# A change to a kernel

A Trainium2 kernel in Tile. Each change is traced through the code before it is run; then its result is given, and at the end why.

## The inputs

From the reference program:

~~~python
D_MODEL = 1024
BATCH = 1
SEQ = 512
DEPTH = 1
POOL_WINDOWS = (2, 4, 8, 16)
POOL_GROUPS = len(POOL_WINDOWS)
POOL_WIDTH = D_MODEL
POOL_GROUP = POOL_WIDTH // POOL_GROUPS
SGU_CHUNK = 128
SGU_WIDTH = D_MODEL
SGU_HEADS = 8
SGU_HEAD_DIM = SGU_WIDTH // SGU_HEADS
N_BRANCHES = 2
IN_WIDTH = POOL_WIDTH + 2 * SGU_WIDTH + N_BRANCHES * D_MODEL
D_FF = 2816
CONV_WIDTH = 3
PLE_DIM = 256
EPS = 1e-6
DEPTH_2 = 2
N_MIXERS = 2
A_HEADS = 16
A_KV_HEADS = 2
A_HEAD_DIM = 64
WINDOW = 128
BLOCK = 128
NUM_BUCKETS = 32
MAX_DISTANCE = 128
B_HEADS = 16
Q_LORA = 256
KV_LORA = 128
QK_NOPE = 64
QK_ROPE = 32
V_DIM = 64
ROPE_BASE = 10000.0
NEG = -1e30
N_A_LAYERS = (DEPTH_2 + 1) // 2
N_B_LAYERS = DEPTH_2 // 2
A_IN_COLS = (A_HEADS + 2 * A_KV_HEADS) * A_HEAD_DIM
B_IN_COLS = Q_LORA + KV_LORA + QK_ROPE
_drawn_inputs = setup_inputs
def setup_inputs(seed=0):
    out = dict(first_inputs(seed))
    for name, value in second_inputs(seed + 1).items():
        if name != "x":
            out[name + "_2"] = value
    return out
def setup_inputs(seed=0):
    import zlib
    import numpy as np
    out = dict(_drawn_inputs(seed))
    spreads = {}
    factors = {'sgu_norm': 8.0,
     'b_spatial': 3.188,
     'conv_b': 3.411,
     'ple_norm': 6.614,
     'a_q_gain_2': 6.822,
     'a_k_gain_2': 6.367,
     'a_sinks_2': 3.137,
     'b_q_norm_2': 8.0,
     'b_kv_norm_2': 5.158,
     'b_q_gain_2': 8.0,
     'b_k_gain_2': 7.998}
    for name, (base, spread) in spreads.items():
        noise = np.random.default_rng([zlib.crc32(name.encode()), seed]).standard_normal(out[name].shape)
        drawn = base * np.exp(spread * noise) if base else spread * noise
        out[name] = __import__('jax').numpy.asarray(drawn.astype(out[name].dtype))
    for name, factor in factors.items():
        out[name] = (out[name] * factor).astype(out[name].dtype)
    return out
~~~

## The kernel

This version passes the check below. Parts that the changes do not touch are left out, as marked.

~~~python
from contextlib import ExitStack
import fractions
import math
import numpy as np
import concourse.bass as bass
import concourse.tile as tile
from concourse import mybir
F32 = mybir.dt.float32
F32R = mybir.dt.float32r
BF16 = mybir.dt.bfloat16
I32 = mybir.dt.int32
AF = mybir.ActivationFunctionType
ALU = mybir.AluOpType
AX = mybir.AxisListType
PSUM = bass.MemoryType.PSUM
DRAM = bass.MemoryType.DRAM
P = 128
S = 512
D = 1024
KD = D // P
DFF = 2816
KF = DFF // P
EPS = 1e-6
WINDOWS = (2, 4, 8, 16)
NEG = -1e30
CH = 1024
AHEAD = 3
FW = 528
NPS = 4
WINDOW = 3413.0
LAG_A = 2
LAG_B = 2
INV_2PI = 159154943091895335768883763372514362034459645740456448747667344
TURN = []
# ... lines 35 to 38 left out
def _blocks(w, ks, c0, c1):
    return [w[k * P:(k + 1) * P, c0:c1] for k in ks]
def _cat(parts):
    return np.concatenate(parts, axis=1)
def pack_mixer(a):
    w = a["w_in"][0]
    out = []
    def proj(c0):
        out.append(_cat(_blocks(w, range(KD), c0, c0 + P)))
    def pool(g):
        wp = a["w_pool"][0][g]
        out.append(_cat([b for m in range(2) for b in _blocks(wp, range(2), m * P, (m + 1) * P)]))
    for g in range(4):
# ... lines 52 to 54 left out
        if g:
            pool(g - 1)
    pool(3)
    for j in range(KD):
        out.append(_cat(_blocks(a["w_branch_a"][0], range(KD), j * P, (j + 1) * P)))
# ... lines 60 to 74 left out
def pack_up_down(wa, wb, wd):
    out = []
    def pair(j):
        for w in (wa, wb):
            out.append(_cat(_blocks(w, range(KD), j * P, (j + 1) * P)))
    def down(half):
        bl = [b for m in range(KD) for b in _blocks(wd, range(half * 11, half * 11 + 11), m * P, (m + 1) * P)]
        for i in range(0, len(bl), 8):
            out.append(_cat(bl[i:i + 8]))
    for j in range(12):
# ... lines 85 to 90 left out
def pack_conv(a):
    w = a["w_up"][0]
    return pack_up_down(w[:, :DFF], w[:, DFF:], a["w_down"][0])
def pack_ple(a):
    out = []
    for j in range(KD):
        out.append(_cat(_blocks(a["w_ple"][0], range(2), j * P, (j + 1) * P)))
        out.append(_cat(_blocks(a["w_ple_gate"][0], range(KD), j * P, (j + 1) * P)))
    return out
def pack_ffn(which, i):
    def f(a):
        return pack_up_down(a[f"ffn{which}_wg_2"][i], a[f"ffn{which}_wu_2"][i], a[f"ffn{which}_wd_2"][i])
    return f
def pack_out(w):
    return [_cat(_blocks(w, range(4 * half, 4 * half + 4), j * P, (j + 1) * P)) for half in range(2) for j in range(KD)]
def pack_attn_a(a):
    w = a["a_w_in_2"][0]
    out = []
    for kk in range(2):
        out.append(_cat(_blocks(w, range(4 * kk, 4 * kk + 4), 1024, 1280)))
    wq = w[:, :1024].reshape(D, 2, 8, 64).transpose(0, 2, 1, 3).reshape(D, 1024)
    for c0 in range(0, 1024, 256):
        for kk in range(2):
            out.append(_cat(_blocks(wq, range(4 * kk, 4 * kk + 4), c0, c0 + 256)))
    wo = a["a_w_out_2"][0].reshape(2, 8, 64, D).transpose(1, 0, 2, 3).reshape(D, D)
    return out + pack_out(wo)
def pack_attn_b(a):
    w = a["b_w_in_2"][0]
    out = []
    for m in range(3):
        out.append(_cat(_blocks(w, range(KD), m * P, (m + 1) * P)))
    out.append(_cat(_blocks(w, range(KD), 384, 416)))
    for g in range(4):
        out.append(_cat(_blocks(a["b_w_uq_2"][0], range(2), g * 384, (g + 1) * 384)))
        out.append(_cat(_blocks(a["b_w_ukv_2"][0], range(1), g * 512, (g + 1) * 512)))
    return out + pack_out(a["b_w_out_2"][0])
def _cols(v):
    return np.ascontiguousarray(v.reshape(-1, P).T)
def _rows(v):
    return np.broadcast_to(v.reshape(1, -1), (P, v.size))
def pack_vecs(a):
# ... lines 132 to 159 left out
    off, n = {}, 0
    for k, v in parts.items():
        off[k] = n
        n += v.shape[1]
    return off, _cat(list(parts.values()))
def pack_consts():
# ... lines 166 to 170 left out
    parts = {
        "id": np.eye(P, dtype=np.float32),
        "ma": np.where((rel >= 0) & (rel < P), 0.0, NEG).astype(np.float32),
        "tri": (r[None, :] >= r[:, None]).astype(np.float32),
        "mb": np.where(r[None, :] <= r[:, None], 0.0, NEG).astype(np.float32),
        "th": np.tile(th, 4).reshape(P, 1),
# ... lines 177 to 180 left out
    off, n = {}, 0
    for k, v in parts.items():
        off[k] = n
        n += v.shape[1]
# ... lines 185 to 204 left out
class View:
    def __init__(self, base, shape, dtype, steps):
        self.base, self.shape, self.dtype, self.steps = base, shape, dtype, steps
    def _then(self, shape, name, *args, dtype=None, **kw):
        return View(self.base, list(shape), dtype or self.dtype, self.steps + [(name, args, kw)])
    def __getitem__(self, idx):
        ix = idx if isinstance(idx, tuple) else (idx,)
        shape = []
        for i, n in enumerate(self.shape):
            if i >= len(ix):
                shape.append(n)
            elif isinstance(ix[i], slice):
                shape.append(len(range(*ix[i].indices(n))))
        return self._then(shape, "__getitem__", idx)
    def bitcast(self, dt):
        return self._then(self.shape, "bitcast", dt, dtype=dt)
    def unsqueeze(self, d):
        return self._then(self.shape[:d] + [1] + self.shape[d:], "unsqueeze", d)
    def to_broadcast(self, shape):
        return self._then(shape, "to_broadcast", list(shape))
    def rearrange(self, pattern, **sizes):
        left, right = pattern.split("->")
        def terms(side):
            out, cur = [], None
            for w in side.replace("(", " ( ").replace(")", " ) ").split():
                if w == "(":
                    cur = []
                elif w == ")":
                    out.append(cur)
                    cur = None
                elif cur is None:
                    out.append([w])
                else:
                    cur.append(w)
            return out
        size = dict(sizes)
        for group, n in zip(terms(left), self.shape):
            known = math.prod(size.get(w, 1) for w in group)
            for w in group:
                size.setdefault(w, n // known)
        shape = [math.prod(size[w] for w in group) for group in terms(right)]
        return self._then(shape, "rearrange", pattern, **sizes)
    def real(self):
        r = self.base.real()
        for name, args, kw in self.steps:
            r = getattr(r, name)(*args, **kw)
        return r
class LazyTile(View):
    def __init__(self, pool, shape, dtype, name, tag, bufs):
        View.__init__(self, self, list(shape), dtype, [])
        self.pool, self.name, self.bufs = pool, name, bufs
        self.slot = (id(pool), tag)
        self.tile = None
        self.written, self.read = [], []
        self.left = 0
    def real(self):
        if self.tile is None:
            self.tile = self.pool.pool.tile(self.shape, self.dtype, name=self.name, tag=self.slot[1], bufs=self.bufs)
        return self.tile
class LazyPool:
    def __init__(self, pool, bufs, space):
        self.pool, self.bufs = pool, bufs
        self.pool_psum, self.is_dram = space == PSUM, space == DRAM
    def tile(self, shape, dtype, name, tag=None, bufs=None):
        return LazyTile(self, shape, dtype, name, tag or name, bufs or self.bufs)
class Instr:
    __slots__ = ("eng", "name", "args", "kw", "deps", "outs", "tiles", "cost", "lat", "new", "table", "n", "after",
                 "ready", "bytes", "key", "rows")
class Engine:
    def __init__(self, order, name):
        self.order, self.name = order, name
    def __getattr__(self, method):
        return lambda *a, **k: self.order.add(self.name, method, a, k)
class Order:
    LAT = 150.0
    TABLES = {AF.Gelu: "g", AF.Silu: "s", AF.Sin: "s", AF.Sigmoid: "d", AF.Exp: "e"}
    def __init__(self, nc):
        self.nc = nc
        self.ops = []
        self.bias = 0
        self.trace = None
        for e in ("tensor", "vector", "scalar", "gpsimd", "sync"):
            setattr(self, e, Engine(self, e))
    @staticmethod
    def _size(v):
        return math.prod(v.shape[1:])
    def _cost(self, o):
        kw, a = o.kw, o.args
        if o.name == "dma_start":
            return 60.0
        if o.eng == "tensor":
            if o.name == "transpose":
                return 107.0
            n = math.prod(kw["rhs"].shape[1:])
            dt = kw["rhs"].dtype
            if dt == F32R:
                return max(n / 2.4 + 0.5, 56.0)
            return 4 * (n / 2.4 + 2.5) if dt == F32 else max(n / 2.4 + 2.5, 27.0)
        out = kw["out"] if "out" in kw else a[0]
        src = kw.get("in_", kw.get("in0", out))
        n = max(self._size(out), self._size(src))
        psum = any(isinstance(v, View) and v.base.pool.pool_psum for v in list(kw.values()) + list(a))
        if o.eng == "scalar":
            extra = sum(isinstance(kw.get(k), View) for k in ("scale", "bias", "accum_out"))
            return n / 1.2 + 95 + 93 * extra
        if o.eng == "vector":
            if o.name == "memset":
                return 20.0
            if o.name == "reciprocal":
                return 6.3 * n + 70
            fast = o.name in ("tensor_copy", "tensor_scalar") and not psum
            return n / (1.92 if fast else 0.96) + 70
        if o.name == "memset":
            return 50.0
        return (3.4 if o.name == "tensor_copy" else 2.24) * n + 80
    def add(self, eng, name, args, kw):
        o = Instr()
        o.eng, o.name, o.args, o.kw = eng, name, args, kw
        o.n = len(self.ops)
        o.key = o.n + self.bias
        vals = list(args) + list(kw.values())
        outs = [kw[k] for k in ("out", "accum_out") if isinstance(kw.get(k), View)]
        if "out" not in kw and args and isinstance(args[0], View):
            outs.append(args[0])
        deps, o.new, o.tiles = set(), [], []
        bases = {}
        for v in vals:
            if isinstance(v, View):
                bases[id(v.base)] = v.base
        wr = {id(v.base) for v in outs}
        for i, b in bases.items():
            o.tiles.append(b)
            b.left += 1
            if not b.written and i in wr and not b.read:
                o.new.append(b)
            deps.update(b.written)
            if i in wr:
                deps.update(b.read)
                if b.pool.is_dram:
                    deps.difference_update(b.written)
                    b.written.append(o)
                else:
                    b.written, b.read = [o], []
            else:
                b.read.append(o)
        o.deps = deps
        o.table = self.TABLES.get(kw.get("func")) if eng == "scalar" else None
        o.cost = self._cost(o)
        o.rows = kw["rhs"].shape[0] / P if "rhs" in kw else 1.0
        o.bytes = 0
        if name == "dma_start":
            v = kw["out"] if isinstance(kw["out"], View) else kw["in_"]
            o.bytes = 4 * math.prod(v.shape)
        self.ops.append(o)
        return o
    def arrange(self):
        import heapq
        count, uses = {}, {}
        after = [[] for _ in self.ops]
        for o in self.ops:
            count[o.n] = len(o.deps)
            o.ready = 0.0
            for d in o.deps:
                after[d.n].append(o)
            for b in o.new:
                uses.setdefault(b.slot, []).append((o.key, b))
        fifo = {k: [b for _, b in sorted(v, key=lambda z: z[0])] for k, v in uses.items()}
        head = {k: 0 for k in fifo}
        free = {k: v[0].bufs for k, v in fifo.items()}
        engines = ("tensor", "vector", "scalar", "gpsimd", "sync")
        wait = {e: [] for e in engines}
        able = {e: [] for e in engines}
        clock = {e: 0.0 for e in engines}
        table, dma = None, 0.0
        warm, busy, window = False, 0.0, 0.0
        done = []
        events = []
        for o in self.ops:
            if not count[o.n]:
                heapq.heappush(wait[o.eng], (0.0, o.key, o.n))
        now, out = 0.0, []
        def fits(o):
            need = {}
            for b in o.new:
                need[b.slot] = need.get(b.slot, 0) + 1
            for k, c in need.items():
                if free[k] < c or any(b not in o.new for b in fifo[k][head[k]:head[k] + c]):
                    return False
            return True
        while len(out) < len(self.ops):
            progress = False
            while events and events[0][0] <= now:
                _, n, kind = heapq.heappop(events)
                progress = True
                for b in self.ops[n].tiles:
                    b.left -= 1
                    if not b.left:
                        free[b.slot] = free.get(b.slot, 0) + 1
            for e in engines:
                if clock[e] > now:
                    continue
                while wait[e] and wait[e][0][0] <= now:
                    _, k, n = heapq.heappop(wait[e])
                    heapq.heappush(able[e], (k, n))
                if not able[e]:
                    continue
                held, pick = [], None
                while able[e] and len(held) < 64:
                    k, n = heapq.heappop(able[e])
                    o = self.ops[n]
                    if (not o.new or fits(o)) and (e != "scalar" or o.table is None or o.table == table
                                                   or not any(self.ops[m].table is not None for _, m in held)):
                        if pick is None or (o.table == table and k < pick[0] + 150):
                            if pick is not None:
                                held.append(pick)
                            pick = (k, n)
                            if e != "scalar" or o.table is None or o.table == table:
                                break
                            continue
                    held.append((k, n))
                for h in held:
                    heapq.heappush(able[e], h)
                if pick is None:
                    continue
                o = self.ops[pick[1]]
                for b in o.new:
                    free[b.slot] -= 1
                    head[b.slot] += 1
                c = o.cost
                if e == "tensor":
                    while now >= window + WINDOW:
                        warm = busy > 0.6 * WINDOW
                        busy, window = 0.0, window + WINDOW
                    if not warm:
                        c *= 2
                    busy += c * o.rows
                if o.table is not None and o.table != table:
                    table = o.table
                    c += 1283.0
                clock[e] = now + c
                if self.trace is not None:
                    self.trace[o.n] = (now, now + c)
                end = now + c
                if o.bytes:
                    dma = max(dma, end + 600.0) + o.bytes / 368.0
                    end = dma + 1500.0
                out.append(o)
                heapq.heappush(events, (end, o.n, 0))
                for x in after[o.n]:
                    x.ready = max(x.ready, end + (0.0 if x.eng == o.eng == "tensor" else self.LAT))
                    count[x.n] -= 1
                    if not count[x.n]:
                        heapq.heappush(wait[x.eng], (x.ready, x.key, x.n))
                progress = True
            if len(out) == len(self.ops):
                break
            nxt = [t for t in [events[0][0] if events else None] + [clock[e] for e in engines]
                   + [wait[e][0][0] for e in engines if wait[e]] if t is not None and t > now]
            if not nxt:
                if progress:
                    continue
                stuck = [(e, self.ops[n].name, n, [b.name for b in self.ops[n].new]) for e in engines
                         for _, n in sorted(able[e])[:2]]
                raise RuntimeError(f"no order found: {stuck}")
# ... lines 469 to 471 left out
    def emit(self):
        def real(v):
            return v.real() if isinstance(v, View) else v
        for o in self.arrange():
            getattr(getattr(self.nc, o.eng), o.name)(*[real(a) for a in o.args],
                                                     **{k: real(v) for k, v in o.kw.items()})
class Weights:
    def __init__(self, nc, pool, flat, sizes):
        self.nc, self.pool, self.flat, self.sizes = nc, pool, flat, sizes
        self.off = 0
        self.made = 0
        self.used = 0
        self.ready = {}
    def _make(self):
        nc, i = self.nc, self.made
        n = self.sizes[i]
        raw = self.pool.tile([P, CH], F32, name="wr", tag="wr", bufs=3)[:, :n]
        h = self.pool.tile([P, CH], F32R, name="wh", tag="wh", bufs=AHEAD + 1)[:, :n]
        lo = self.pool.tile([P, CH], F32R, name="wl", tag="wl", bufs=AHEAD + 1)[:, :n]
        src = self.flat[self.off:self.off + P * n].rearrange("(p n) -> p n", p=P)
        first = i == 0
        step = n // 4 if first else n
        for o in range(0, n, step):
            c = slice(o, o + step)
            nc.sync.dma_start(out=raw[:, c], in_=src[:, c])
            nc.scalar.copy(out=h[:, c], in_=raw[:, c])
            (nc.vector if first else nc.gpsimd).tensor_tensor(out=lo[:, c], in0=raw[:, c], in1=h[:, c].bitcast(F32),
                                                              op=ALU.subtract)
        self.ready[i] = (h, lo)
        self.off += P * n
        self.made += 1
    def next(self, n):
        while self.made < len(self.sizes) and self.made <= self.used + AHEAD:
            self._make()
        assert self.sizes[self.used] == n, (self.used, self.sizes[self.used], n)
        r = self.ready.pop(self.used)
        self.used += 1
        return r
class Core:
    def __init__(self, ctx, tc, A, sizes, vo, co):
        self.tc, self.A = tc, A
        self.nc = nc = Order(tc.nc)
        def pool(name, bufs, space=None):
            kw = {} if space is None else {"space": space}
            return LazyPool(ctx.enter_context(tc.tile_pool(name=name, bufs=bufs, **kw)), bufs, space)
        self.cp = pool("c", 1)
        self.xp = pool("x", 1)
        self.wp = pool("w", 1)
        self.opp = pool("op", 22)
        self.fp = pool("f", 1)
        self.smp = pool("sm", 2)
        self.pp = pool("ps", 8, PSUM)
        self.dp = pool("dr", 1, DRAM)
        self.vo, self.co = vo, co
        self.vec = self.cp.tile([P, A["vec"].shape[1]], F32, name="vec")
        self.con = self.cp.tile([P, A["con"].shape[1]], F32, name="con")
        self.ones = self.cp.tile([P, P], F32, name="ones")
        self.mcol = self.cp.tile([P, 1], F32, name="mcol")
        self.x = [self.xp.tile([P, S], F32, name=f"x{j}") for j in range(KD)]
        self.W = Weights(nc, self.wp, A["w"], sizes)
        self.bg = []
    def start(self, x_in):
        nc, A = self.nc, self.A
        nc.sync.dma_start(out=self.vec, in_=A["vec"])
        for j in range(KD):
            nc.sync.dma_start(out=self.x[j], in_=x_in[j * P:(j + 1) * P, :])
            if j == 0:
                self.W._make()
        nc.sync.dma_start(out=self.con, in_=A["con"])
        nc.vector.memset(self.ones, 1.0)
        nc.vector.memset(self.mcol, 1.0 / D)
    def c(self, name, n, o=0):
        i = self.co[name] + o
        return self.con[:, i:i + n]
    def v(self, name, j=0, n=1):
        i = self.vo[name] + j
        return self.vec[:, i:i + n]
    def f(self, n=S):
        return self.fp.tile([P, FW], F32, name="f", tag="f", bufs=12)[:, :n]
    def e(self, n=S, dt=F32):
        return self.fp.tile([P, FW], dt, name="e", tag="e", bufs=6)[:, :n]
    def op(self):
        t = self.opp.tile([P, 2, S], F32R, name="op", tag="op")
        return t[:, 0], t[:, 1]
    def opf(self):
        return self.opp.tile([P, 2 * S], F32, name="opf", tag="op")
    def ps(self):
        return self.pp.tile([P, S], F32, name="ps", tag="ps", bufs=NPS)
    def pt(self):
        return self.pp.tile([P, S], F32, name="pt", tag="pt", bufs=8 - NPS)
    def sm(self, tag, shape, dt=F32, bufs=None):
        return self.smp.tile([P] + shape, dt, name=tag, tag=tag, bufs=bufs)
    def scratch(self):
        t, at = self.opf(), [0]
        def take(n, dt=F32):
            r = t[:, at[0]:at[0] + n]
            at[0] += n
            return r if dt == F32 else r.bitcast(dt)
        return take
    def step(self, n=1):
        for _ in range(n):
            if self.bg:
                self.bg.pop(0)()
    def mm(self, ps, w, x, start, stop):
        te = self.nc.tensor
        te.matmul(ps, lhsT=w[0], rhs=x[0], start=start, stop=False)
        te.matmul(ps, lhsT=w[0], rhs=x[1], start=False, stop=False)
        te.matmul(ps, lhsT=w[1], rhs=x[0], start=False, stop=stop)
    def proj(self, ops, w, o=0, ps=None):
        ps = ps if ps is not None else self.ps()
        for k in range(len(ops)):
            self.mm(ps, self.wsl(w, o + k * P, P), ops[k], k == 0, k == len(ops) - 1)
        return ps
    def wsl(self, w, o, n):
        return w[0][:, o:o + n], w[1][:, o:o + n]
    def split(self, src, dst=None, scale=None):
        nc = self.nc
        h, lo = dst if dst is not None else self.op()
        if scale is None:
            nc.scalar.copy(out=h, in_=src)
            nc.vector.tensor_tensor(out=lo, in0=src, in1=h.bitcast(F32), op=ALU.subtract)
        else:
            nc.scalar.activation(out=h, in_=src, func=AF.Copy, scale=scale)
            nc.vector.scalar_tensor_tensor(out=lo, in0=src, scalar=scale, in1=h.bitcast(F32),
                                           op0=ALU.mult, op1=ALU.subtract)
        return h, lo
# ... lines 598 to 610 left out
    def sumsq(self, srcs):
        nc = self.nc
        acc = None
        for s in srcs:
            q = self.f()
            nc.scalar.activation(out=q, in_=s, func=AF.Square)
            if acc is None:
                acc = q
            else:
                nc.vector.tensor_tensor(out=acc, in0=acc, in1=q, op=ALU.add)
        return acc
    def mean_tok(self, acc, n):
        nc = self.nc
        ps = self.pt()
        for t in range(4):
            nc.tensor.matmul(ps[:, t:t + 1], lhsT=acc[:, t * P:(t + 1) * P], rhs=self.mcol, start=True, stop=True)
        v = self.sm("msv", [4])
        nc.vector.tensor_scalar(out=v, in0=ps[:, 0:4], scalar1=float(D) / n, scalar2=EPS, op0=ALU.mult, op1=ALU.add)
        return v
    def rstd_tok(self, tag="rtok"):
        return self.rsqrt(self.mean_tok(self.sumsq(self.x), D), 4, tag)
    def bcast(self, y):
        nc = self.nc
        dg = self.f()
        for t in range(4):
            nc.vector.tensor_scalar(out=dg[:, t * P:(t + 1) * P], in0=self.c("id", P), scalar1=y[:, t:t + 1],
                                    scalar2=None, op0=ALU.mult)
        ps = self.pt()
        nc.tensor.matmul(ps, lhsT=self.ones, rhs=dg, start=True, stop=True)
        o = self.f()
        nc.scalar.copy(out=o, in_=ps)
        return o
    def operands(self, gain):
        return [self.split(self.x[j], scale=gain[:, j:j + 1]) for j in range(KD)]
    def mul(self, out, a, b):
        self.nc.vector.tensor_tensor(out=out, in0=a, in1=b, op=ALU.mult)
        return out
    def mixer(self):
        nc, W = self.nc, self.W
        xo = self.operands(self.v("mix", 0, KD))
        rt = self.rstd_tok()
        rB = self.bcast(rt)
        ws, bs = [], []
        tri = self.c("tri", P)
        for i in range(2):
            ws.append(self.e())
            bs.append(self.e())
            nc.gpsimd.dma_start(out=ws[i], in_=self.A["wsT"][:, i * S:(i + 1) * S])
            nc.gpsimd.dma_start(out=bs[i], in_=self.A["bsp"][:, i * S:(i + 1) * S])
            w4 = ws[i].rearrange("p (h t) -> p h t", h=4)
            nc.gpsimd.tensor_tensor(out=w4, in0=w4, in1=tri.unsqueeze(1).to_broadcast([P, 4, P]), op=ALU.mult)
        def window(g, j):
            w = WINDOWS[g]
            ps = self.proj(xo, W.next(CH))
            z = self.f(FW)
            nc.vector.memset(z[:, 0:16], 0.0)
            self.mul(z[:, 16:], ps, rB)
            cur, sh = z, 1
            while sh < w:
                nx = self.f(FW)
                nc.vector.memset(nx[:, 0:16], 0.0)
                nc.gpsimd.tensor_tensor(out=nx[:, 16:], in0=cur[:, 16:], in1=cur[:, 16 - sh:FW - sh], op=ALU.add)
                cur, sh = nx, 2 * sh
            self.mul(cur[:, 16:16 + w - 1], cur[:, 16:16 + w - 1], self.c(f"rc{w}", w - 1))
            o = self.f()
            nc.vector.scalar_tensor_tensor(out=o, in0=cur[:, 16:], scalar=1.0 / w, in1=z[:, 16:],
                                           op0=ALU.mult, op1=ALU.subtract)
            return self.split(o)
        pooled, ya = {}, {}
        def pool(g):
            w = W.next(4 * P)
            for m in range(2):
                ps = self.proj(pooled[g], w, m * 2 * P)
                ya[2 * g + m] = self.split(ps, scale=self.v("psc", 2 * g + m))
        def gate():
            ps = self.proj(xo, W.next(CH))
            s = self.mul(self.f(), ps, rB)
            nc.scalar.activation(out=s, in_=s, func=AF.Sigmoid)
            return s
        tt = []
        for g in range(4):
            pooled[g] = []
            for j in range(2):
                pooled[g].append(window(g, j))
                tt.append(gate())
            if g:
                pool(g - 1)
        pool(3)
        ya = [ya[j] for j in range(KD)]
        for j in range(KD):
# ... lines 701 to 724 left out
        def mix(h, u):
            ps = self.ps()
            d0 = (h % 4) * P
            for n in range(4):
                nc.tensor.matmul(ps[:, n * P:(n + 1) * P], lhsT=vo[n][:, h * P:(h + 1) * P],
                                 rhs=wso[:, n, (h % 2) * P:(h % 2 + 1) * P], start=True, stop=True)
            o = self.f()
            nc.vector.scalar_tensor_tensor(
# ... lines 733 to 738 left out
        for h in range(8):
            ps = self.proj(xo, W.next(CH))
            u = self.mul(self.f(), ps, rB)
            nc.scalar.activation(out=u, in_=u, func=AF.Gelu)
            if prev is not None:
                mix(*prev)
            if h % 2 == 0:
# ... lines 746 to 763 left out
    def out_proj(self, ops):
        for m in range(KD):
            ps = self.proj(ops, self.W.next(CH))
            self.nc.vector.tensor_tensor(out=self.x[m], in0=ps, in1=self.x[m], op=ALU.add)
    def half_proj(self, ops, m):
        ps = self.proj(ops, self.W.next(4 * P))
        self.nc.vector.tensor_tensor(out=self.x[m], in0=ps, in1=self.x[m], op=ALU.add)
    def up_down(self, pair, scale):
        nc, W = self.nc, self.W
        hid = {}
        def down(half):
            n, w, left = 0, None, 88
            for m in range(KD):
                ps = self.ps()
                for k in range(11):
                    if n % 8 == 0:
                        w = W.next(min(8, left) * P)
                        left -= 8
                    self.mm(ps, self.wsl(w, (n % 8) * P, P), hid[half * 11 + k], k == 0, k == 10)
                    n += 1
                if scale == 1.0:
                    nc.vector.tensor_tensor(out=self.x[m], in0=ps, in1=self.x[m], op=ALU.add)
                else:
                    nc.vector.scalar_tensor_tensor(out=self.x[m], in0=ps, scalar=scale, in1=self.x[m],
                                                   op0=ALU.mult, op1=ALU.add)
# ... lines 789 to 800 left out
        def conv(i):
            ps = self.proj(xo, W.next(CH))
            u = self.f(2 + S)
            nc.vector.memset(u[:, 0:2], 0.0)
            self.mul(u[:, 2:], ps, rB)
            c = self.f()
            nc.scalar.activation(out=c, in_=u[:, 2:], func=AF.Identity, scale=self.v("cw2", i), bias=self.v("cb", i))
            nc.vector.scalar_tensor_tensor(out=c, in0=u[:, 1:1 + S], scalar=self.v("cw1", i), in1=c,
                                           op0=ALU.mult, op1=ALU.add)
            nc.vector.scalar_tensor_tensor(out=c, in0=u[:, 0:S], scalar=self.v("cw0", i), in1=c,
                                           op0=ALU.mult, op1=ALU.add)
            return c
        def pair(j):
            a = conv(j)
            nc.scalar.activation(out=a, in_=a, func=AF.Gelu)
            b = conv(KF + j)
            self.mul(a, a, b)
            return self.split(a)
        self.up_down(pair, 1.0)
    def ple(self):
        nc, W = self.nc, self.W
        po = []
        for k in range(2):
            t = self.f()
            nc.gpsimd.dma_start(out=t, in_=self.A["pT"][k * P:(k + 1) * P, :])
            po.append(self.split(t))
        xo = self.operands(self.v("ple", 0, KD))
# ... lines 828 to 837 left out
    def final_and_ffn(self):
        nc = self.nc
        gg = self.sm("gg", [KD])
        self.mul(gg, self.v("fin", 0, KD), self.v("f10", 0, KD))
        xo = self.operands(gg)
        r1 = self.bcast(self.rstd_tok())
        for j in range(KD):
            nc.vector.scalar_tensor_tensor(out=self.x[j], in0=self.x[j], scalar=self.v("fin", j), in1=r1,
                                           op0=ALU.mult, op1=ALU.mult)
        rB = self.bcast(self.rstd_tok())
        self.mul(rB, rB, r1)
        self.swiglu(xo, rB)
    def ffn(self, name):
        xo = self.operands(self.v(name, 0, KD))
        rB = self.bcast(self.rstd_tok())
        self.swiglu(xo, rB)
    def swiglu(self, xo, rB):
        nc, W = self.nc, self.W
        def pair(j):
            ps = self.proj(xo, W.next(CH))
            g = self.mul(self.f(), ps, rB)
            nc.scalar.activation(out=g, in_=g, func=AF.Silu)
            ps = self.proj(xo, W.next(CH))
            u = self.mul(self.f(), ps, rB)
            self.mul(g, g, u)
            return self.split(g)
        self.up_down(pair, 0.5)
    def plan_bias(self):
        nc, A = self.nc, self.A
        self.bias = self.dp.tile([16, P, 4, 2 * P], F32, name="bias")
        st = {}
        def setup():
            np_ = S + P
            pos = self.opf().bitcast(I32)[:, :np_]
            nc.gpsimd.dma_start(out=pos, in_=A["pos"][:, :np_])
            sc = self.scratch()
            rbd, d = sc(P), sc(64)
            nc.gpsimd.dma_start(out=rbd, in_=A["rbd"])
            tmp = sc(np_, I32)
            nc.vector.tensor_scalar(out=tmp, in0=pos[:, :np_], scalar1=12, scalar2=None, op0=ALU.arith_shift_right)
            self.hi = self.cp.tile([P, np_], F32, name="poshi")
            self.lo = self.cp.tile([P, np_], F32, name="poslo")
# ... lines 880 to 886 left out
            for i in range(3):
                b = self.cp.tile([P, 64], BF16, name=f"rbp{i}")
# ... lines 889 to 892 left out
        def chunk(n, sh, c):
            if c % 2 == 0:
                st["s"] = [self.e().rearrange("p (h s) -> p h s", h=8) for _ in range(2)]
            i0 = 32 * (n - 1 + sh) + 8 * c
            sh3 = [P, 4, P]
            qa, qb = n * P, (n + 1) * P
            g = self.fp.tile([P, 8, P], BF16, name="g", tag="e", bufs=6)
# ... lines 900 to 912 left out
            pv = ps.rearrange("p (s h) -> p h s", h=16)
            m = self.c("ma", 32, sh * P + 32 * c).unsqueeze(1).to_broadcast([P, 8, 32])
            o = 32 * (c % 2)
            for hb in range(2):
                nc.vector.tensor_tensor(out=st["s"][hb][:, :, o:o + 32], in0=pv[:, 8 * hb:8 * hb + 8],
                                        in1=m, op=ALU.add)
            if c % 2:
                s0 = sh * P + 32 * (c - 1)
                st["out"] = [(self.bias[8 * hb:8 * hb + 8, :, n, s0:s0 + 64].rearrange("h q s -> q h s"), st["s"][hb])
                             for hb in range(2)]
        def flush():
            for dst, src in st.pop("out", []):
                nc.sync.dma_start(out=dst, in_=src)
        def step(*at):
            flush()
            chunk(*at)
        self.bg.append(setup)
        for n in range(4):
            for sh in range(2):
                if n or sh:
                    for c in range(4):
                        self.bg.append(lambda n=n, sh=sh, c=c: step(n, sh, c))
        self.bg.append(flush)
    def transpose(self, ps, src):
        self.nc.tensor.transpose(out=ps, in_=src, identity=self.c("id", P))
    def attn_a(self):
        nc, W = self.nc, self.W
# ... lines 940 to 943 left out
        def tok(pss):
            w = [W.next(CH) for _ in range(2)]
            for t in range(4):
                for k in range(KD):
                    self.mm(pss[t], (xo[k][0][:, t * P:(t + 1) * P], xo[k][1][:, t * P:(t + 1) * P]),
                            self.wsl(w[k // 4], (k % 4) * 256, 256), k == 0, k == KD - 1)
        def norms(fs, tag):
            nh = fs[0].shape[1] // 64
            ss = self.sm("ass" + tag, [2, nh])
            for i, f in enumerate(fs):
                q = self.f(nh * 64)
                nc.gpsimd.tensor_tensor(out=q, in0=f, in1=f, op=ALU.mult)
                nc.vector.tensor_reduce(out=ss[:, i], in_=q.rearrange("p (h d) -> p h d", h=nh), axis=AX.X, op=ALU.add)
            sv = ss.rearrange("p a b -> p (a b)")
            nc.vector.tensor_scalar(out=sv, in0=sv, scalar1=1.0 / 64, scalar2=EPS, op0=ALU.mult, op1=ALU.add)
            y = self.rsqrt(sv, 2 * nh, "ay" + tag)
            for i, f in enumerate(fs):
                f = f.rearrange("p (h d) -> p h d", h=nh)
                self.mul(f, f, y[:, i * nh:(i + 1) * nh].unsqueeze(2).to_broadcast([P, nh, 64]))
        def turned(srcs):
            ps = self.pt()
            for t in range(4):
                self.transpose(ps[:, t * P:(t + 1) * P], srcs[t])
            return ps
        def project():
            banks = [self.ps() for _ in range(2)]
            pss = [banks[t // 2][:, (t % 2) * 256:(t % 2) * 256 + 256] for t in range(4)]
            tok(pss)
            return pss
# ... lines 973 to 980 left out
        kb = [self.opp.tile([P, 2, S], F32R, name="op", tag="op") for _ in range(2)]
# ... lines 982 to 988 left out
        def quarter():
            pss = project()
            f = [self.f() for _ in range(2)]
            for t in range(4):
                nc.scalar.activation(out=f[t // 2][:, (t % 2) * 256:(t % 2 + 1) * 256], in_=pss[t], func=AF.Copy,
                                     scale=rt[:, t:t + 1])
            norms(f, "q")
            fs.append(f)
        def queries(j):
            o = (j % 2) * P
            return self.split(turned([fs[j // 2][t // 2][:, (t % 2) * 256 + o:(t % 2) * 256 + o + P] for t in range(4)]),
                              scale=gq)
# ... lines 1001 to 1082 left out
    def plan_rope(self):
        nc = self.nc
        N = 64
        def setup():
# ... lines 1087 to 1103 left out
            def frac(dst, src):
                nc.vector.tensor_copy(out=ki, in_=src)
                nc.vector.tensor_tensor(out=dst, in0=src, in1=ki, op=ALU.subtract)
# ... lines 1107 to 1111 left out
            def centre(dst, src, shift):
                nc.vector.tensor_scalar(out=dst, in0=src, scalar1=shift, scalar2=None, op0=ALU.add)
                nc.vector.tensor_scalar(out=pr, in0=dst, scalar1=12582912.0, scalar2=None, op0=ALU.add)
                nc.vector.tensor_scalar(out=pr, in0=pr, scalar1=12582912.0, scalar2=None, op0=ALU.subtract)
                nc.vector.tensor_tensor(out=dst, in0=dst, in1=pr, op=ALU.subtract)
                nc.vector.tensor_scalar(out=dst, in0=dst, scalar1=0.49999997, scalar2=-0.49999997,
                                        op0=ALU.min, op1=ALU.max)
# ... lines 1119 to 1126 left out
            for nm in ("bqr", "bkr"):
                tc_ = self.cp.tile([P, 4, 32], F32, name="tc" + nm)
                ts_ = self.cp.tile([P, 4, 32], F32, name="ts" + nm)
# ... lines 1130 to 1137 left out
    def attn_b(self):
# ... lines 1139 to 1141 left out
        mbb = self.cp.tile([P, P], BF16, name="mbb")
        idb = self.cp.tile([P, P], BF16, name="idb")
        nc.vector.tensor_copy(out=mbb, in_=self.c("mb", P))
        nc.vector.tensor_copy(out=idb, in_=self.c("id", P))
# ... lines 1146 to 1247 left out
        def turned(srcs):
            ps = self.pt()
            for t in range(4):
                self.transpose(ps[:96, t * P:(t + 1) * P], srcs[t])
            return ps[:96]
        dst = [(0, 0), (1, 0), (2, 0), (1, 3 * P)]
        def heads(st, hd):
            qT, kT = self.f()[:96], self.f()[:96]
            nc.scalar.activation(out=qT, in_=turned([q[:, hd] for q in st["q"]]), func=AF.Copy,
                                 scale=self.v("bq")[:96])
            nc.vector.tensor_scalar(out=kT, in0=turned([k[:, hd] for k in st["k"]]), scalar1=self.v("bk")[:96],
                                    scalar2=None, op0=ALU.mult)
            return qT, kT
# ... lines 1261 to 1334 left out
    def emit(self):
        with self.tc.manual_schedule():
            self.nc.emit()
    def finish(self, y):
        for j in range(KD):
            self.nc.sync.dma_start(out=y[j * P:(j + 1) * P, :], in_=self.x[j])
PHASES = [
# ... lines 1342 to 1365 left out
def body(tc, A, phases, sizes, vo, co):
    with ExitStack() as ctx:
        core = Core(ctx, tc, A, sizes, vo, co)
        core.start(A["xT"])
        core.plan_bias()
        core.plan_rope()
        for _, f in phases:
            f(core)
        core.finish(A["yT"])
        core.emit()
def kernel(**inputs):
# ... lines 1377 to 1381 left out
    A = {}
    for name, arr in arrays.items():
        A[name] = nc.dram_tensor(f"in_{name}", arr.shape, mybir.dt.from_np(arr.dtype), kind="ExternalInput").ap()
    A["yT"] = nc.dram_tensor("out_y", (D, S), F32, kind="ExternalOutput").ap()
# ... lines 1386 to 1391 left out
~~~

## The check

Each version is built for the chip and then run in the instruction-level simulator with its race detector on. The run must end, and the outputs must be finite and agree with the reference within bounds. A version can fail by a data race, a semaphore race, a deadlock, NaN or inf, wrong values, a read of memory that it has not written, or a refusal by the build. The simulator fills memory that was never written with NaN and refuses most reads of bytes that still belong to an earlier tile. Tile gives a tile its slot at its first write; tiles of one tag take their slots in the order in which the code first writes them, while other ready work may be reordered; a deadlock over slots is found when the kernel is built.

## Change 1, to the kernel above

~~~diff
--- before.py
+++ after.py
@@ -244,6 +244,22 @@
                 size.setdefault(w, n // known)
         shape = [math.prod(size[w] for w in group) for group in terms(right)]
         return self._then(shape, "rearrange", pattern, **sizes)
+    def box(self):
+        whole = [(0, n) for n in self.base.shape]
+        if self.base.pool.pool_psum or not self.steps or self.steps[0][0] != "__getitem__":
+            return whole
+        ix = self.steps[0][1][0]
+        ix = ix if isinstance(ix, tuple) else (ix,)
+        out = []
+        for i, n in enumerate(self.base.shape):
+            if i >= len(ix):
+                out.append((0, n))
+            elif isinstance(ix[i], slice):
+                r = range(*ix[i].indices(n))
+                out.append((r.start, r.stop))
+            else:
+                out.append((ix[i], ix[i] + 1))
+        return out
     def real(self):
         r = self.base.real()
         for name, args, kw in self.steps:
@@ -255,7 +271,7 @@
         self.pool, self.name, self.bufs = pool, name, bufs
         self.slot = (id(pool), tag)
         self.tile = None
-        self.written, self.read = [], []
+        self.uses = []
         self.left = 0
     def real(self):
         if self.tile is None:
@@ -327,26 +343,24 @@
         if "out" not in kw and args and isinstance(args[0], View):
             outs.append(args[0])
         deps, o.new, o.tiles = set(), [], []
-        bases = {}
         for v in vals:
-            if isinstance(v, View):
-                bases[id(v.base)] = v.base
-        wr = {id(v.base) for v in outs}
-        for i, b in bases.items():
-            o.tiles.append(b)
-            b.left += 1
-            if not b.written and i in wr and not b.read:
-                o.new.append(b)
-            deps.update(b.written)
-            if i in wr:
-                deps.update(b.read)
-                if b.pool.is_dram:
-                    deps.difference_update(b.written)
-                    b.written.append(o)
-                else:
-                    b.written, b.read = [o], []
-            else:
-                b.read.append(o)
+            if isinstance(v, View) and v.base not in o.tiles:
+                o.tiles.append(v.base)
+                v.base.left += 1
+                if not v.base.uses:
+                    o.new.append(v.base)
+        for write, vs in ((False, [v for v in vals if isinstance(v, View) and not any(v is w for w in outs)]),
+                          (True, outs)):
+            for v in vs:
+                box, kept = v.box(), []
+                for use in v.base.uses:
+                    p, pbox, pwrite = use
+                    meet = all(a < d and c < b for (a, b), (c, d) in zip(box, pbox))
+                    if p is not o and meet and (write or pwrite):
+                        deps.add(p)
+                    if not (write and p is not o and all(a <= c and d <= b for (a, b), (c, d) in zip(box, pbox))):
+                        kept.append(use)
+                v.base.uses = kept + [(o, box, write)]
         o.deps = deps
         o.table = self.TABLES.get(kw.get("func")) if eng == "scalar" else None
         o.cost = self._cost(o)
@@ -669,7 +683,8 @@
             while sh < w:
                 nx = self.f(FW)
                 nc.vector.memset(nx[:, 0:16], 0.0)
-                nc.gpsimd.tensor_tensor(out=nx[:, 16:], in0=cur[:, 16:], in1=cur[:, 16 - sh:FW - sh], op=ALU.add)
+                eng = nc.gpsimd if sh in (1, 4) else nc.vector
+                eng.tensor_tensor(out=nx[:, 16:], in0=cur[:, 16:], in1=cur[:, 16 - sh:FW - sh], op=ALU.add)
                 cur, sh = nx, 2 * sh
             self.mul(cur[:, 16:16 + w - 1], cur[:, 16:16 + w - 1], self.c(f"rc{w}", w - 1))
             o = self.f()
~~~

### Trace

1. The diff, hunk by hunk.
- Hunk 1 adds `View.box()`: one (start, stop) range per dimension of the base tile, from the first step only. It returns the whole tile for PSUM, for no steps, or when the first step is not `__getitem__`.
- Hunk 2 replaces `written, read` on `LazyTile` by one list `uses`.
- Hunk 3 rewrites the dependency code in `Order.add`: `o.tiles`, `left`, `o.new`, `deps`. It touches every pool and tag, and the DRAM tile `bias`.
- Hunk 4 moves the window add to VectorE when `sh` is 2 or 8. It touches tag "f" tiles `nx` and `cur`, shape [128, 528].

2. What `deps` decides. `emit` replays `arrange()` under `with self.tc.manual_schedule():`, and no printed line sets a semaphore. Tile derives its waits from the emitted order. A missing edge in `deps` could therefore appear as a reader emitted before its writer, that is, an unwritten read or wrong values. The question is whether any true edge is lost.

3. Is `box()` ever smaller than the real access? Later steps are `__getitem__`, `bitcast`, `unsqueeze`, `to_broadcast` and `rearrange`, and all stay inside the bytes of the first slice.
- `t[:, 0]` on [128, 2, 512] gives (0,128),(0,1),(0,512), and `t[:, 1]` gives (1,2) in the middle, so `h` and `lo` are disjoint, as the bytes are.
- `self.opf().bitcast(I32)[:, :np_]` starts with `bitcast` and gets the whole tile.
- `scratch` takes `t[:, at[0]:at[0] + n]` as its first step, which is exact.
- A positive stepped slice gives start to stop, a superset. No negative integer index appears in the printed lines.

The box is never too small.

4. Is a box that is too large harmful? `self.f(FW)` returns `tile[:, :n]`, so `z[:, 0:16]` and `z[:, 16:]` both have box (0,128),(0,528). For `meet` that only adds edges. For pruning it matters: a write whose box covers `pbox` drops the earlier use, although it wrote fewer bytes. Test on `window`:
- memset M writes `z[:, 0:16]`: uses = [M].
- `self.mul(z[:, 16:], ps, rB)` Z meets M, so `deps.add(p)`, and M is dropped: uses = [Z].
- The first add reads `cur[:, 15:527]`, which includes column 15 from M. It depends on Z, and Z depends on M.

Covering a non-empty `pbox` implies `meet`, and `write` is true, so every dropped use is first added to `deps`. The dropping write stays with a box that covers the dropped one, so any later access that met the old use meets the new one. The chain holds by transitivity.

5. In-place operations. In `activation(out=s, in_=s, ...)` the same object is in `outs`, so only the write pass sees it. A write depends on earlier reads and writes alike through `(write or pwrite)`, so the read-after-write edge survives. In `self.mul(cur[:, 16:16 + w - 1], cur[:, 16:16 + w - 1], ...)` the views are distinct objects: the read pass appends (o, box, False), and the write pass keeps it because `p is not o` fails. No self-edge arises.

6. PSUM. `pool_psum` forces the whole tile, so each matmul depends on the previous write and reads of that tile, as before. In `mm`, the three matmuls with `start=start`, False, False stay chained. In `project`, `pss[0]` and `pss[1]` share a bank: `tok` runs t = 0 for k = 0..7 before t = 1 begins with `start=True`, and the write chain on the tile keeps that. Two groups never interleave in one bank.

7. DRAM `bias`. Each write is `self.bias[8 * hb:8 * hb + 8, :, n, s0:s0 + 64]`, box (8hb,8hb+8),(0,128),(n,n+1),(s0,s0+64). The first chunk pair, n = 0, sh = 1, c = 1, gives s0 = 128; c = 3 gives 192; the last, n = 3, sh = 1, c = 3, gives 192. The 28 boxes are disjoint, so the writes stay mutually free as under `difference_update`. Readers depend on the writes they meet. The readers in `attn_a` are left out.

8. `o.new`. It now marks the first traced use of any kind, where the old code required a write. For a tile first read, the old code never took a slot count; the printed code shows every tile written first (`nc.sync.dma_start(out=self.vec`, the memsets, `nc.scalar.copy(out=h`). `v.base not in o.tiles` compares by identity, as `View` prints no `__eq__`, so `left` rises once per instruction.

9. Can a second write overtake the instruction that holds `o.new`? This is new, because disjoint writes are now unordered. Then `real()` would create the tile before `fits` granted it.
- `split`: `lo` reads `h.bitcast(F32)`, box (0,1), so it follows the copy that is first.
- Tags "f", "e", "wr", "wh", "wl": every view starts with `[:, :n]`, so all writes meet. The four quarter loads of chunk 0 (`step = n // 4`, 256 columns) stay chained.
- `norms`: `ss[:, 0]` and `ss[:, 1]` are disjoint. Each reduce waits on its GpSimd square `q`, a new "f" tile, and `fits` grants those in fifo order, so reduce 0 becomes ready first. Reduce 0 could be held only if both slots of the tag ("assq", bufs 2) were taken, which needs two earlier quarters still unread.
- `scratch` in `setup`: `rbd` is first by DMA and `tmp` is disjoint. `tmp` waits on the `pos` DMA, while `rbd` waits for its "op" slot, next in fifo after `pos`. With 22 slots an overtake needs the tag full at that moment.

An overtake remains possible. Its effect would be on the slot count only: the data edges of step 4 hold, and a release needs `left` to reach 0, which includes the holder of `o.new`. At worst it ends as a slot deadlock at build; the printed lines do not force it.

10. The moved add, for g = 3, w = 16: sh = 1 GpSimd, 2 VectorE, 4 GpSimd, 8 VectorE, and the loop ends at 16. At sh = 8, `in1 = cur[:, 8:520]` is 512 wide, matching `nx[:, 16:]`, and columns 8..15 come from `nc.vector.memset(nx[:, 0:16], 0.0)` of the previous trip. Output and inputs are different tiles. Both inputs are fp32 SBUF starting at partition 0, so the hang of two inputs in different quadrants, from the Trainium skill page "VectorE: DVE Perf Modes", does not apply. Its VectorE neighbour is the memset of the same tile, on disjoint columns and chained in `deps`. The arithmetic is the same fp32 add. The "f" count per trip is unchanged, and `_cost` prices the vector case at 512/0.96 + 70.

11. Weighing. No true edge is lost in the printed code, PSUM order is unchanged, and the moved add is legal. No fault is certain. The possible one is a slot deadlock from step 9, in code partly left out (`attn_a`, `setup`, `plan_rope`). The riskiest new access is a read after a pruned writer, closed by `if p is not o and meet and (write or pwrite): deps.add(p)` running before the drop. The version is expected to pass.

Verdict before the run: it passes the check (chance of passing: 77 in 100).

### Result

The version deadlocked.

~~~text
DeadlockException: Deadlock detected!
Tile wr_4298 (needed by I-4299, InstDMACopy from kernel.py::490) is waiting for a slot of tag 'wr' (without tag= or offset=, a tile's tag is its name) of pool 'w' (bufs=3); all of that tag's slots are held by wr_4133, wr_4183, wr_4247.
Tile op_4265 (needed by I-4266, InstTensorCopy from kernel.py::490) is waiting for a slot of tag 'op' (without tag= or offset=, a tile's tag is its name) of pool 'op' (bufs=22); all of that tag's slots are held by op_118, op_2528, op_2565, op_2603, op_2641, op_2679, op_2717, op_2755, op_2793, op_2927, op_3059, op_3185, op_3306, op_3434, op_3551, op_3672, op_3789, op_3910, op_4027, op_4148, op_96, opf_484.
If the tiles on a line above must be live at the same time, raise bufs= for their tag or give some of them another tag.
  line 1401, in kernel: with tile.TileContext(nc) as tc:
~~~

## Trying a fix

Step 9 names it: a disjoint write overtook the `o.new` holder, so `real()` took an uncounted slot. Early op_96, op_118 and opf_484 still hold three of 22, leaving none for op_4265; wr_4298 likely waits behind it. Every later use must depend on the holder.

~~~diff
--- before.py
+++ after.py
@@ -350,4 +350,7 @@
                 if not v.base.uses:
                     o.new.append(v.base)
+                    v.base.first = o
+                else:
+                    deps.add(v.base.first)
         for write, vs in ((False, [v for v in vals if isinstance(v, View) and not any(v is w for w in outs)]),
                           (True, outs)):
~~~

Each later use now waits for the instruction that `fits` admits, so `real()` creates a tile only when its slot is counted, and at most 22 "op" tiles are live. Disjoint writes after the first stay free. The added edges point backward in the trace and make no cycle; writes to `bias` gain one edge to the first write. The remaining risk is a fault in left-out code that the deadlock hid. Chance of passing: 84 in 100.

The patched version passed the check.

The pass confirms that tying a tile's later uses to its `o.new` holder ends the deadlock (the patched version was not run on a chip). The numbers in the message show that op_96, op_118 and opf_484 got their slots early. Which of their writes came before the `o.new` holder is not shown, since the lines that write them are partly left out; that part of the link is inferred. The patch cures the fault. It gives up the planned overlap of a tile's first write with its disjoint later ones, `bias` included. "Every later use must depend on the holder" is too strong: emission after it suffices.

## Why change 1 failed

The rule comes from `arrange`: it charges `free[b.slot] -= 1` only for the instruction holding `o.new`, and `(not o.new or fits(o))` lets an instruction with an empty `o.new` through without a slot check. No instruction may therefore be emitted for an on-chip tile before that holder. Before the change `deps.update(b.written)` guaranteed this, since each later write to such a tile depended, directly or through a chain, on the first.

On a chip. The build stops while the instructions are being ordered, so no program exists and nothing reaches a chip.

The trace in hindsight. Step 9 found the mechanism and named a slot deadlock, then set it aside: "With 22 slots an overtake needs the tag full at that moment." That condition is false. `fits` refuses on `free[k] < c`, but also when the tile is not at the head of `fifo[k]`, and the `o.new` holder can still be waiting on its own `deps` or for its engine, which may be busy or may pick a lower key. In each case its siblings can pass, and a tile created early keeps a slot that `free` does not count until the holder runs; the tag can fill in the meantime. Step 9 also never visited `kb = [self.opp.tile([P, 2, S], F32R, name="op", tag="op") ...]`, a pair of "op" tiles allocated outside `self.op()`, whose writers are left out.

"Its effect would be on the slot count only" was weighed too lightly: that count is what makes the fixed order schedulable. One more statement is false. "Every view starts with `[:, :n]`" fails for `g` in `chunk`, a tag "e" tile with no such slice. Step 11 should have ranked the slot deadlock above a pass.

To carry over. When a change narrows dependencies from whole tiles to regions in a scheduler that charges a slot at one designated first instruction, check that every other access to the tile is still emitted after that instruction. Test it with the first instruction held: by a full tag, by its place in the slot order, by its own inputs, or by a busy engine.
